# A change to a kernel

A Trainium2 kernel in Tile. Each change is traced through the code before it is run; then its result is given, and at the end why.

## The inputs

From the reference program:

~~~python
D_MODEL = 1024
BATCH = 1
SEQ = 256
DEPTH = 2
HEAD_DIM = 64
D_MIX = D_MODEL
RET_HEADS = 4
GMLP_GROUPS = 4
NSA_HEADS = 8
NSA_KV_HEADS = 2
NSA_GROUP = NSA_HEADS // NSA_KV_HEADS
RET_WIDTH = RET_HEADS * HEAD_DIM
GMLP_WIDTH = GMLP_GROUPS * HEAD_DIM
NSA_WIDTH = NSA_HEADS * HEAD_DIM
KV_WIDTH = NSA_KV_HEADS * HEAD_DIM
N_BRANCH = 3
RET_CHUNK = 128
GMLP_CHUNK = 128
CMP_LEN = 32
CMP_STRIDE = 16
CMP_HIDDEN = 128
SEL_BLOCK = 64
SEL_TOPK = 8
WINDOW = 512
NSA_Q_BLOCK = 64
ROPE_THETA = 10000.0
N_EXPERTS = 16
N_EXPERT_GROUPS = 4
EXPERTS_PER_GROUP = N_EXPERTS // N_EXPERT_GROUPS
EXPERT_TOPK = 2
D_EXPERT = 512
NORM_EPS = 1e-6
NEG_INF = -1e30
FORCE_SCORE = 1e4
IN_SPLITS = (RET_WIDTH, RET_WIDTH, RET_WIDTH, RET_WIDTH, GMLP_WIDTH, GMLP_WIDTH, NSA_WIDTH,
             KV_WIDTH, KV_WIDTH, KV_WIDTH, KV_WIDTH, KV_WIDTH, KV_WIDTH, NSA_HEADS * N_BRANCH)
N_IN = sum(IN_SPLITS)
kernel_name = "hybrid_retention_gmlp_nsa_grouped_moe"
~~~

The reference program's inputs, by name, type and shape:

~~~text
x: float32 [1, 256, 1024]
c: float32 [1, 1024]
positions: int32 [1, 256]
ada_w: float32 [2, 1024, 6144]
ada_b: float32 [2, 6144]
norm_mix_g: float32 [2, 1024]
norm_ffn_g: float32 [2, 1024]
w_in: float32 [2, 1024, 2840]
w_out: float32 [2, 1024, 1024]
ret_norm_g: float32 [2, 4, 64]
gmlp_ln_g: float32 [2, 256]
gmlp_ws: float32 [2, 4, 128, 128]
gmlp_b: float32 [2, 4, 128]
nsa_q_norm_g: float32 [2, 64]
nsa_k_norm_g: float32 [2, 3, 64]
cmp_pe_k: float32 [2, 32, 64]
cmp_pe_v: float32 [2, 32, 64]
cmp_w1_k: float32 [2, 32, 64, 128]
cmp_w2_k: float32 [2, 128, 64]
cmp_w1_v: float32 [2, 32, 64, 128]
cmp_w2_v: float32 [2, 128, 64]
router_w: float32 [1024, 16]
router_b: float32 [16]
moe_w_gate: float32 [2, 16, 1024, 512]
moe_w_up: float32 [2, 16, 1024, 512]
moe_w_down: float32 [2, 16, 512, 1024]
~~~

## The kernel

This version passes the check below. Parts that the changes do not touch are left out, as marked.

~~~python
import contextlib
import numpy as np
import concourse.bass as bass
import concourse.tile as tile
from concourse import mybir
from concourse.masks import make_identity
F32 = mybir.dt.float32
F32R = mybir.dt.float32r
BF16 = mybir.dt.bfloat16
I32 = mybir.dt.int32
AF = mybir.ActivationFunctionType
OP = mybir.AluOpType
AX = mybir.AxisListType
PSUM = bass.MemoryType.PSUM
L = 2
S = 256
NE = 16
CAP = 64
RING = 11
RES = 13
ND = 4
CAB = (((0, 2, 15), (0, 0, 16)), ((2, 4, 4), (0, 2, 8), (2, 4, 15), (0, 0, 16)))
SW = 32
NST = 4
ST0 = 4
HOT = 4
NBIG = 10
CAPS = [CAP] * HOT + [CAP + SW] + [CAP] * (NBIG - HOT - 1) + [SW] * (NE - NBIG)
XGR = (((0, 0, CAP), (1, 64, CAP), (2, 128, CAP), (3, 192, CAP)),
       ((4, 0, CAP), (5, 64, CAP), (6, 128, CAP), ("x", 192, SW)),
       ((7, 0, CAP), (8, 64, CAP), (9, 128, CAP), (10, 192, SW)),
       ((11, 0, SW), (12, 32, SW), (13, 64, SW), (14, 96, SW), (15, 128, SW)))
TB = 1
PEV = ((3,), ())
LK = 2
F1 = True
F2 = False
ENG3 = (mybir.EngineType.PE, mybir.EngineType.Activation, mybir.EngineType.DVE, mybir.EngineType.Pool)
NOVF = 8
OVE = 12
CAB0 = (0, 0)
OFL = True
WARM = (1, 6)
WV = (0, 1, 5)
NPA = ("0011", "0011")
S4P = ("00000000", "01111111")
WP = (3, 3)
TASKV = ((2, 3, 4, 5), (2, 3, 4, 5))
XRA = ((1, 1), (1, 0))
XSV = ((1, 1), (1, 0))
ADB = "D"
LAG = (0, 0, 1, 3)
FIRST = "a0 00 a1 10 a2 20 a3 a4 01 a5 11 a6 21 a7"
RETJ = (0, 1)
EPS = 1e-6
OVF = True
NEG = -1e30
GK = 2.0 * float(np.sqrt(2.0 / np.pi))
TWO_PI = 2.0 * float(np.pi)
C1 = 6.28125
C2 = 0.0019350051879882812
C3 = TWO_PI - C1 - C2
ORDER = ["s3 cmp s5 a01.0 a01.1 a01.2 a01.3 s4 a02.0 a02.1 o1 o0 a02.2 a02.3 a10.0 a10.1 a10.2 a10.3".split(),
         "s0 s1 s2 cmp s3 a11.0 a11.1 s5 a11.2 a11.3 s4 a12.0 a12.1 o1 o0 a12.2 a12.3".split()]
FILL = [["00000000", "00000000", "10101010", "10100000", "00", "21212121", "2222000000000000", 0],
        ["01010101", "01010101", "00000000", "00101010", "00", "10101010", "2222000000000000", 0, "000000000000000000000000"]]
SM = {}
_o = 0
for _n, _w in (("adab", 48), ("gmix", 8), ("gffn", 8), ("pe", 32), ("retg", 2), ("lng", 2),
               ("qkg", 4), ("w2", 128), ("cT", 8)):
    SM[_n] = (_o, _w)
    _o += _w
SMW = _o
def trunk(tc, I, out):
    nc = tc.nc
    P = 128
    V, A, G, T, Y = nc.vector, nc.scalar, nc.gpsimd, nc.tensor, nc.sync
    import contextlib
    ctx = contextlib.ExitStack()
    with ctx:
        cp = ctx.enter_context(tc.tile_pool(name="cp", bufs=1))
        ring = ctx.enter_context(tc.tile_pool(name="ring", bufs=RING))
        ps = ctx.enter_context(tc.tile_pool(name="ps", bufs=8, space=PSUM))
        up = ctx.enter_context(tc.tile_pool(name="up", bufs=1))
        NB = {"b8": 2, "c6": 2, "f4": 3, "t2": 7, "k1": 7, "wh": 5}
        def tl(cls, shape, name, dt=F32):
            return up.tile([P] + shape, dt, tag=cls, name=name, bufs=NB[cls])
        def sml(shape, name, dt=F32, bufs=1):
            return up.tile([P] + shape, dt, tag="s_" + name, name=name, bufs=bufs)
        def bank(tag="W", name="pw"):
            return ps.tile([P, 512], F32, tag=tag if ND else "b", name=name, bufs=(ND if tag == "D" else 8 - ND))
        def slot(src, name="slot"):
            n = src.shape[-1]
            t = ring.tile([P, 2048], F32, tag="slot", name=name)
            Y.dma_start(t[:, :n], src)
            return t
        def slots(src, name="slot"):
            n = src.shape[-1] // 2
            return [slot(src[:, n * i:n * i + n], name) for i in range(2)]
        sm = [cp.tile([P, SMW], F32, name=f"sm{l}") for l in range(L)]
        xT = cp.tile([P, 8, S], F32, name="xT")
        def smv(l, n):
            o, w = SM[n]
            return sm[l][:, o:o + w]
        ident = cp.tile([P, P], F32, name="ident")
        make_identity(nc, ident)
        epsc = cp.tile([P, 3], F32, name="epsc")
        G.memset(epsc[:, 0:1], EPS)
        G.memset(epsc[:, 1:2], 64.0 * EPS)
        G.memset(epsc[:, 2:3], 1.0)
        onesd = cp.tile([P, P], F32, name="onesd")
        G.memset(onesd, 1.0 / 1024)
        def sigm(out, x, scale=-1.0):
            A.activation(out, x, AF.Exp, scale=scale)
            A.activation(out, out, AF.Ln, bias=epsc[:, 2:3])
            A.activation(out, out, AF.Exp, scale=-1.0)
        def gelu(out, x, shape):
            a = tl("t2", shape, "gl")
            A.activation(a, x, AF.Square)
            V.tensor_scalar(a, a, 0.044715, 1.0, op0=OP.mult, op1=OP.add)
            V.tensor_tensor(a, a, x, op=OP.mult)
            sigm(a, a, -GK)
            V.tensor_tensor(out, a, x, op=OP.mult)
        def exp_ln_tables():
            return A.preload_act_table_set("natural_log_exp_and_others")
        exp_ln_tables()
        cb_ = tl("f4", [1024], "cb_")
        A.dma_start(cb_, I["c"].to_broadcast([P, 1024]))
        pi = tl("k1", [S], "pi", I32)
        Y.dma_start(pi, I["pos"].to_broadcast([P, S]))
        fr = cp.tile([P, 2], F32, name="fr")
        Y.dma_start(fr, I["freq"])
        Y.dma_start(xT, I["xT"])
        A.dma_start(sm[0], I["sm"][0])
        sb_ = cp.tile([P, 1024], F32, name="sb_")
        sigm(sb_, cb_)
        V.tensor_tensor(sb_, sb_, cb_, op=OP.mult)
        sT = cp.tile([P, 8], F32, name="sT")
        scol = cp.tile([P, 8, 32], F32, name="scol")
        sel2 = cp.tile([P, 2], F32, name="sel2")
        sigm(sT, smv(0, "cT"))
        V.tensor_tensor(sT, sT, smv(0, "cT"), op=OP.mult)
        V.tensor_copy(scol, sT.unsqueeze(2).to_broadcast([P, 8, 32]))
        for hf in range(2):
            V.tensor_tensor(sel2[:, hf:hf + 1], ident[:, 32 * hf:32 * hf + 1], ident[:, 64 + 32 * hf:65 + 32 * hf], op=OP.add)
        cosT = cp.tile([P, S], F32, name="cosT")
        sinT = cp.tile([P, S], F32, name="sinT")
        ang = tl("k1", [S], "ang")
        V.tensor_copy(ang, pi)
        V.tensor_scalar(ang, ang, fr[:, 0:1], None, op0=OP.mult)
        kf = tl("k1", [S], "kf")
        V.tensor_scalar(kf, ang, 1.0 / TWO_PI, 12582912.0, op0=OP.mult, op1=OP.add)
        V.tensor_scalar(kf, kf, -12582912.0, None, op0=OP.add)
        for cst in (C1, C2, C3):
            V.scalar_tensor_tensor(ang, kf, -cst, ang, op0=OP.mult, op1=OP.add)
        V.tensor_scalar(ang, ang, 3.1415925, -3.1415925, op0=OP.min, op1=OP.max)
        def angles(after):
            with tc.issue_after(after):
                A.activation(sinT, ang, AF.Sin, scale=fr[:, 1:2])
                sin_ = A.activation(cosT, ang, AF.Sin, scale=0.5)
            V.tensor_tensor(cosT, cosT, cosT, op=OP.mult)
            V.tensor_scalar(cosT, cosT, -2.0, 1.0, op0=OP.mult, op1=OP.add)
            with tc.issue_after(sin_.ins):
                return exp_ln_tables()
        mods = [cp.tile([P, 48], F32, name=f"mod{l}") for l in range(L)]
        def load_ada(l, q, s):
            return slots(I["adaw"][l, q, s], "adaslot")
        def ada_half(l, q, k, w):
            d = slice(16 * q + 2 * k, 16 * q + 2 * k + 2)
            mv_, ab_ = mods[l][:, d], smv(l, "adab")[:, d]
            for b in range(2):
                wb = w[:, 1024 * b:1024 * b + 1024]
                V.scalar_tensor_tensor(wb, wb, 1.0, sb_, op0=OP.mult, op1=OP.mult, accum_out=mv_[:, b:b + 1])
            V.tensor_tensor(mv_, mv_, ab_, op=OP.add)
        def ada_tasks(l, v, ws):
            ws = [w for p_ in ws for w in p_]
            if v not in PEV[l]:
                return [lambda k=k: ada_half(l, v // 2, 4 * (v % 2) + k, ws[k]) for k in range(4)]
            st = []
            tag = "W" if v in WV else "D"
            def step(k):
                if k == 0:
                    st.append(bank(tag, "pad"))
                for kk in range(2):
                    for hf in range(2):
                        j = 32 * (2 * kk + hf)
                        T.matmul(st[0][j:j + 32, :], scol[:, 2 * k + kk, :], ws[k][:, 1024 * kk + 512 * hf:1024 * kk + 512 * hf + 512],
                                 start=k == 0, stop=k == 3, skip_group_check=True)
                if k == 3:
                    pc = tl("t2", [512], "pc")
                    A.copy(pc, st[0])
# ... lines 192 to 194 left out
                    V.tensor_tensor(mod(l, v).rearrange("p (h i) -> p h i", h=2), pt[:, :8].rearrange("p (i h) -> p h i", h=2),
                                    smv(l, "adab")[:, 8 * v:8 * v + 8].rearrange("p (h i) -> p h i", h=2), op=OP.add)
            return [lambda k=k: step(k) for k in range(4)]
        def mod(l, v):
            return mods[l][:, v:16:2] if l == 0 and v < 2 else mods[l][:, 8 * v:8 * v + 8]
        def load_s(l, i):
            return slots(I["win4"][l] if i == 5 else I["win"][l, i], "winslot")
        def half(src, i):
            n = src.shape[-1] // 2
            return [slot(src[:, n * i:n * i + n])]
# ... lines 205 to 210 left out
        bo = cp.tile([P, 2, P], F32, name="bo")
# ... lines 212 to 215 left out
        perm = cp.tile([P, P], F32, name="perm")
# ... lines 217 to 220 left out
        kc = cp.tile([P, 16], F32, name="kc")
        capc = cp.tile([P, 16], F32, name="capc")
        identb = cp.tile([P, P], BF16, name="identb")
# ... lines 224 to 228 left out
        trib = cp.tile([P, 2, P], BF16, name="trib")
        V.tensor_copy(trib, tri)
        ub = cp.tile([P, P], BF16, name="ub")
# ... lines 232 to 234 left out
        oneb = cp.tile([P, P], BF16, name="oneb")
        G.memset(oneb, 1.0)
        zb = cp.tile([P, P], BF16, name="zb")
        G.memset(zb, 0.0)
        cm01 = cp.tile([P, 2, 16], F32, name="cm01")
# ... lines 240 to 242 left out
        cmneg = cp.tile([P, 2, 16], F32, name="cmneg")
# ... lines 244 to 246 left out
        hm = cp.tile([P, 4, 2], F32, name="hm")
# ... lines 248 to 252 left out
        iot = cp.tile([P, 2, CAP], F32, name="iot")
# ... lines 254 to 258 left out
        csel = cp.tile([P, 2, 2, 16], F32, name="csel")
# ... lines 260 to 266 left out
        kcr = cp.tile([P, 2, 16], F32, name="kcr")
        G.memset(kcr, 0.0)
        W4 = cp.tile([P, 8, 16], F32, name="W4")
        G.memset(W4, 0.0)
        cu = cp.tile([P, 2, 24], F32, name="cu")
        G.memset(cu, 0.0)
        dec = cp.tile([P, 4, 256], F32, name="dec")
        rw = cp.tile([P, 8, 16], F32, name="rw")
        rb = cp.tile([P, 16], F32, name="rb")
        sel4 = cp.tile([P, 16], F32, name="sel4")
# ... lines 277 to 279 left out
        def tables(after):
            with tc.issue_after(after):
                exp_ln_tables()
        def rms_r(l, src, last=None):
            pm = bank("W", "pm")
            for c in range(8):
                sq = tl("k1", [S], "sq")
                sq_ = A.activation(sq, src[:, c, :], AF.Square)
                T.matmul(pm[:, :S], onesd, sq, start=c == 0, stop=c == 7)
            if last is not None:
                last(sq_.ins)
            r = tl("k1", [S], "r")
            A.activation(r, pm[:, :S], AF.Ln, bias=epsc[:, 0:1])
            A.activation(r, r, AF.Exp, scale=-0.5)
            return r
        def rms(l, gname, vs, vc, src):
            gs = sml([8], "gs", bufs=2)
            V.scalar_tensor_tensor(gs, mod(l, vc), 1.0, smv(l, gname), op0=OP.add, op1=OP.mult)
            r = rms_r(l, src)
            h = tl("b8", [8, S], "h")
            for c in range(8):
                t = tl("k1", [S], "ht")
                V.scalar_tensor_tensor(t, src[:, c, :], gs[:, c:c + 1], r, op0=OP.mult, op1=OP.mult)
                A.activation(h[:, c, :], t, AF.Identity, bias=mod(l, vs)[:, c:c + 1])
            return h
        wc, fl = [0], [0]
        def whl(wv, n):
            hl = tl("wh", [2, 512], "whl", F32R)
            hi, lo = hl[:, 0, :n], hl[:, 1, :n]
            with contextlib.ExitStack() as st:
                for i_ in fence[1:]:
                    st.enter_context(tc.issue_after(i_))
                A.copy(hi, wv)
                wc[0] += 1
                (G if wc[0] % WP[fl[0]] == 0 else V).tensor_tensor(lo, wv, hi.bitcast(F32), op=OP.subtract)
            return hi, lo
        def mm3(o, a, b, start, stop):
            T.matmul(o, a[0], b[0], start=start, stop=False, skip_group_check=True)
            T.matmul(o, a[0], b[1], start=False, stop=False, skip_group_check=True)
            T.matmul(o, a[1], b[0], start=False, stop=stop, skip_group_check=True)
# ... lines 320 to 338 left out
        for l in range(L):
            yy_ = []
            with contextlib.nullcontext():
                for nm in ("yhi", "ylo"):
                    t = ring.tile([P, 8, S], F32R, tag="slot", name=nm)
                    V.tensor_copy(t[:, 0, 0:1], epsc[:, 0:1])
                    yy_.append(t)
            yhi, ylo = yy_
            ld = dict(ld0) if l == 0 else {}
# ... lines 348 to 363 left out
            def fill(n):
                for _ in range(int(n)):
                    if tasks:
                        tasks.pop(0)()
            if True:
                pp = up
# ... lines 370 to 375 left out
                def hchunk(c):
                    if l == 0:
                        ada_half(0, 0, c, a00[c])
                        V.scalar_tensor_tensor(gs[:, c:c + 1], mods[l][:, 2 * c + 1:2 * c + 2], 1.0, smv(l, "gmix")[:, c:c + 1],
                                               op0=OP.add, op1=OP.mult)
                    sh = mod(l, 0)[:, c:c + 1]
                    t = tl("k1", [S], "ht")
                    V.scalar_tensor_tensor(t, xT[:, c, :], gs[:, c:c + 1], r, op0=OP.mult, op1=OP.mult)
                    A.activation(hhi[:, c, :], t, AF.Identity, bias=sh)
                    V.scalar_tensor_tensor(hlo[:, c, :], t, sh, hhi[:, c, :].bitcast(F32), op0=OP.add, op1=OP.subtract)
# ... lines 386 to 388 left out
                def put(k0, n, src):
                    A.copy(yhi[:, k0:k0 + n, :], src)
                    V.tensor_tensor(ylo[:, k0:k0 + n, :], src, yhi[:, k0:k0 + n, :].bitcast(F32), op=OP.subtract)
                qkg = smv(l, "qkg")
                pgs = []
                for i in range(4):
                    t = sml([P], "pg", bufs=3)
                    V.tensor_scalar(t, perm, qkg[:, i:i + 1], None, op0=OP.mult)
                    pgs.append(t)
                wsT = tl("t2", [4, P], "wsT")
                bsv = sml([2, P], "bsv")
                def small_loads(after):
                    with tc.issue_after(after):
                        A.dma_start(wsT, I["ws"][l].rearrange("p (g t) -> p g t", g=4))
                        A.dma_start(bsv, I["bs"][l].rearrange("p (t n) -> p t n", t=2))
                        if l == 0:
                            A.dma_start(dec, I["decay"])
                            A.dma_start(rw, I["rw"])
                            A.dma_start(rb, I["rb"])
                            A.dma_start(sm[1], I["sm"][1])
                    G.affine_select(out=wsT, in_=wsT, compare_op=OP.is_ge,
                                    fill=0.0, base=0, pattern=[[0, 4], [1, P]], channel_multiplier=-1)
                def dz(idx, dst_fn, tag="D"):
                    pz = [bank(tag, "pz") for _ in range(2)]
                    def step(c):
                        w = whl(ld[f"s{idx}"][c // 4][:, 512 * (c % 4):512 * (c % 4) + 512], 512)
                        for t in range(4):
                            d = slice(P * t, P * t + P)
                            mm3(pz[t // 2][:, S * (t % 2):S * (t % 2) + S], (w[0][:, d], w[1][:, d]),
                                (hhi[:, c, :], hlo[:, c, :]), c == 0 and t % 2 == 0, c == 7)
                        if c == 7:
                            for t in range(2):
                                dst_fn(2 * t, pz[t].rearrange("p (u n) -> p u n", u=2))
                    return step
                def tm(idx, n, dst_fn, tag="D"):
                    pz = [bank(tag, "pz") for _ in range(2)]
                    def step(c):
                        w = whl(ld[f"s{idx}"][c // 4][:, n * (c % 4):n * (c % 4) + n], n)
                        for tt in range(2):
                            d = slice(P * tt, P * tt + P)
                            mm3(pz[tt][:, :n], (hhi[:, c, d], hlo[:, c, d]), w, c == 0, c == 7)
                        if c == 7:
                            for tt in range(2):
                                dst_fn(tt, pz[tt])
                    return step
                def run(*steps):
                    for c in range(8):
                        for step in steps:
                            step(c)
# ... lines 438 to 440 left out
                def s0(t, pz):
                    if t == 0:
                        small_loads(A.copy(zkc, pz).ins)
                    else:
                        A.copy(zk, pz)
                        A.activation(sqk, pz, AF.Square)
                qn = tl("f4", [4, S], "qn")
                def s1(t, pz):
                    zq = tl("t2", [2, S], "zq")
                    sqq = tl("t2", [2, S], "sqq")
                    A.copy(zq, pz)
                    A.activation(sqq, pz, AF.Square)
                    rope_norm(pp, zq, sqq, S, 2, qkg[:, 0:1], pgs[0], cosT, sinT, qn[:, t:t + 2, :], 1, epsc[:, 1:2])
                vt = tl("f4", [2, 512], "vt")
                def s2(tag):
                    return tm(2, 512, lambda tt, pz: A.copy(vt[:, tt, :], pz), tag)
                if l:
                    run(dz(0, s0), lambda c: fill(FILL[l][8][c]))
                else:
                    steps = [hchunk, dz(0, s0)] + [dz(1, s1)][:LK] + [s2("W")][:LK - 1]
# ... lines 461 to 468 left out
                E = tl("f4", [2, 16, 2, 16], "E")
# ... lines 470 to 519 left out
                if l or LK < 1:
                    run(dz(1, s1), lambda c: fill(FILL[l][8][8 + c]))
                if l or LK < 2:
                    run(s2("D"), lambda c: fill(FILL[l][8][16 + c]))
                rr = tl("f4", [4, S], "rr")
                def s3(t, pz):
                    zr = tl("t2", [2, S], "zr")
                    A.copy(zr, pz)
                    pr = bank("W", "prr")
                    T.matmul(pr, perm, zr, start=True, stop=True)
                    b_ = tl("t2", [2, S], "zrb")
                    cb = cosT.unsqueeze(1).to_broadcast([P, 2, S])
                    sb = sinT.unsqueeze(1).to_broadcast([P, 2, S])
                    V.tensor_tensor(b_, pr.rearrange("p (t n) -> p t n", t=2), sb, op=OP.mult)
                    V.tensor_tensor(zr, zr, cb, op=OP.mult)
                    V.tensor_tensor(rr[:, t:t + 2, :], zr, b_, op=OP.add)
                run(dz(3, s3), lambda c: fill(FILL[l][0][c]))
                bd = comp()
                gv = tl("t2", [2, 256], "gv")
                gat = sml([2, 24], "gat")
                def s5(tt, pz):
                    sigm(gat[:, tt, :], pz[:, 256:280])
                    gelu(gv[:, tt, :], pz[:, :256], [256])
                run(tm(5, 280, s5), lambda c: fill(FILL[l][1][c]))
                gatv = gat.rearrange("p t (h b) -> p t h b", b=3)
                def cmp_soft():
# ... lines 546 to 566 left out
                def cmp_turn(cs):
                    pct = bank("W", "pct")
                    for qt in range(2):
                        T.transpose(pct[:, P * qt:P * qt + P], cs[:, qt].rearrange("p h n -> p (h n)"), ident)
                    pcT = tl("k1", [S], "pcT")
                    V.tensor_copy(pcT, pct[:, :S])
                    return pcT
                def scores(j):
                    p = tl("c6", [2, 2, 384], "p")
                    for qt in range(2):
# ... lines 577 to 594 left out
                        for g in range(2):
                            for b in range(2):
                                if NPA[l][2 * g + b] == "1":
                                    A.activation(pq[:, g, b, :], pq[:, g, b, :], AF.Copy, scale=su[:, g, b:b + 1])
                                else:
                                    V.tensor_scalar(pq[:, g, b, :], pq[:, g, b, :], su[:, g, b:b + 1], None, op0=OP.mult)
                    return p
                def values(j, p):
                    pT = tl("c6", [2, 2, 384], "pT")
                    pt = bank("W", "ptp")
                    for g in range(2):
                        for b in range(2):
                            T.transpose(pt[:, (2 * g + b) * P:(2 * g + b) * P + P], p[:, g, b, :P], ident)
                    A.copy(pT[:, :, :, 0:P], pt.rearrange("p (g b n) -> p g b n", g=2, b=2))
                    for g in range(2):
                        pt = bank("W", "ptp")
# ... lines 611 to 614 left out
                        if g:
                            A.copy(pT[:, g, :, P:384], pt.rearrange("p (b n) -> p b n", b=2))
                        else:
                            V.tensor_copy(pT[:, g, :, P:384], pt.rearrange("p (b n) -> p b n", b=2))
                    po = bank("W", "po")
                    for b in range(2):
                        for kc in range(2):
                            for g in range(2):
                                T.matmul(po[64 * g:64 * g + 64, P * kc:S],
                                         vt[:, kc, 256 + 128 * b + 64 * g:256 + 128 * b + 64 * g + 64],
                                         pT[:, g, b, S * kc:S + P * kc], start=b == 0 and kc == 0, stop=False,
                                         skip_group_check=True)
                    T.matmul(po[:, :S], bd[:, j].rearrange("p h d -> p (h d)"), pcT, start=False, stop=True,
# ... lines 628 to 655 left out
                def s4(t, pz):
                    if t == 0:
                        e = tl("t2", [2, S], "sge")
                        sigm(e, pz)
                        V.tensor_tensor(e, e, pz, op=OP.mult)
                        V.tensor_tensor(yr, e, yr, op=OP.mult)
                        put(0, 2, yr)
                    else:
                        u = tl("t2", [2, S], "gu")
                        gelu(u, pz, [2, S])
                        V.tensor_tensor(yg, u, yg, op=OP.mult)
                        put(2, 2, yg)
                s4c, s4d = [0], []
                def s4_step(n=1):
                    for _ in range(int(n)):
                        if not s4d:
                            s4d.append(dz(4, s4))
                        s4d[0](s4c[0])
                        fill(FILL[l][2][s4c[0]])
                        s4c[0] += 1
                pj = {0: scores(0)}
                cs = cmp_soft()
                for j in range(4):
# ... lines 679 to 685 left out
                    s4_step(S4P[l][2 * j])
                    values(j, pj.pop(j))
                    fill(FILL[l][5][2 * j + 1])
                    s4_step(S4P[l][2 * j + 1])
# ... lines 690 to 699 left out
                for t in range(2):
# ... lines 701 to 706 left out
                    V.scalar_tensor_tensor(sg[:, t], pg[:, :S].rearrange("p (n m) -> p n m", n=2), smv(l, "lng")[:, t:t + 1],
                                           bsv[:, t, :].unsqueeze(1).to_broadcast([P, 2, P]), op0=OP.mult, op1=OP.add)
                while s4c[0] < 8:
                    s4_step()
                pw = [bank("D", f"pw{i}") for i in range(4)]
                def wsplit(k, hf):
                    return whl(ld[f"o{k // 4}"][k % 4 // 2][:, 1024 * (k % 2) + 512 * hf:1024 * (k % 2) + 512 * hf + 512], 512)
                def wmul(w, k, hf, u, stop):
                    m = 4 * hf + u
                    d = slice(P * u, P * u + P)
                    mm3(pw[m // 2][:, S * (m % 2):S * (m % 2) + S], (w[0][:, d], w[1][:, d]), (yhi[:, k, :], ylo[:, k, :]),
                        k == 4 and u % 2 == 0, stop)
                def wout(k, hf, stop):
                    w = wsplit(k, hf)
                    for u in range(4):
                        wmul(w, k, hf, u, stop)
# ... lines 723 to 729 left out
                ss = sml([2, 2], "ss")
                pts, pl = [], None
                for hf in range(2):
                    for k in (2, 3):
# ... lines 734 to 753 left out
                    for tt in range(2):
# ... lines 755 to 760 left out
                        (V.tensor_copy if XSV[hf][tt] else A.copy)(xs, pt)
                        pts.append(xs)
                    for u in range(4):
                        T.matmul(pq[32 * u:32 * u + 32, :S], rwg[:, 4 * hf + u, :], xT[:, 4 * hf + u, :], start=hf == 0, stop=hf == 1,
# ... lines 765 to 772 left out
def moe(tc, nc, l, env):
    g_ = dict(env)
    I, slots, bank, rms, mod, xT = (g_[k] for k in ("I", "slots", "bank", "rms", "mod", "xT"))
    ident, rw, rb, ub, oneb, zb, iot, W4 = (g_[k] for k in ("ident", "rw", "rb", "ub", "oneb", "zb", "iot", "W4"))
    P = 128
    V, A, G, T, Y = nc.vector, nc.scalar, nc.gpsimd, nc.tensor, nc.sync
    reuse = []
    def kept(mk):
        def f(*a, **kw):
            if not reuse:
                return mk(*a, **kw)
            key = (mk, {"paT": "ppg", "pth": "ppg", "py": "pgx"}.get(a[-1], a[-1])) if mk is bank_ else (mk, a[2] if mk is tl_ else a[1])
            if key not in reuse[0]:
                reuse[0][key] = mk(*a, **kw)
            return reuse[0][key]
        return f
    tl_, sml_, bank_ = g_["tl"], g_["sml"], bank
    tl, sml, bank = kept(tl_), kept(sml_), kept(bank_)
    mp = None
    if True:
        gs2, ss, pts, pl, epsc = (g_[k] for k in ("gs2", "ss", "pts", "pl", "epsc"))
# ... lines 794 to 804 left out
        def fence_(i_, on):
            return tc.issue_after(i_.ins) if on else contextlib.nullcontext()
        late = []
        def tokens():
            for q in range(2):
                for tt in range(2):
                    d = slice(512 * q, 512 * q + 512)
                    xs = pts[2 * q + tt]
                    A.activation(xs, xs, AF.Copy, scale=rt[:, tt:tt + 1])
                    A.copy(hi[:, tt, d], xs)
                    if XRA[q][tt]:
                        G.tensor_tensor(lo[:, tt, d], xs, hi[:, tt, d].bitcast(F32), op=OP.subtract)
                    else:
                        late.append(lambda tt=tt, d=d, xs=xs: V.tensor_tensor(lo[:, tt, d], xs, hi[:, tt, d].bitcast(F32), op=OP.subtract))
        def sm_(shape, nm, dt=F32):
            return sml(shape, nm, dt)
# ... lines 821 to 834 left out
        def wins(x, Wt, nm):
            n = x.shape[1]
            for d in range(1, 4):
                lo_, hi_ = x[:, :, 0:4 - d], x[:, :, d:4]
                V.tensor_tensor(Wt[:, :, d:d + 5 * (3 - d) + 1:5], lo_, hi_, op=OP.is_ge)
                V.tensor_tensor(Wt[:, :, 4 * d:4 * d + 5 * (3 - d) + 1:5], hi_, lo_, op=OP.is_gt)
            o_ = sm_([n, 4], nm)
            V.tensor_reduce(o_, Wt.rearrange("p n (e f) -> p n e f", e=4), axis=AX.X, op=OP.add)
            return o_
# ... lines 844 to 848 left out
        V.tensor_reduce(gsc.rearrange("p t g -> p (t g)"), st, axis=AX.X, op=OP.add)
        V.tensor_scalar(wn, wn, 1.5, None, op0=OP.is_ge)
        wg = wins(gsc, W4[:, 0:2, :], "wg")
        o1 = sm_([2, 16], "o1", BF16)
# ... lines 853 to 913 left out
        def sort():
            kc, capc, cu = g_["kc"], g_["capc"], g_["cu"]
            key = sm_([16], "nf")
            V.scalar_tensor_tensor(key, idn[:, 1, :], 16.0, kc, op0=OP.mult, op1=OP.add)
            V.tensor_scalar(idn[:, 0, :], iot[:, 0, 0:16], -1.0, None, op0=OP.add)
            cmp_ = tl("k1", [16, 16], "cmq")
            V.tensor_tensor(cmp_, key.unsqueeze(1).to_broadcast([P, 16, 16]), key.unsqueeze(2).to_broadcast([P, 16, 16]), op=OP.is_ge)
            rank = sm_([16], "gat")
            V.tensor_reduce(rank, cmp_, axis=AX.X, op=OP.add)
            nd = NE - NST
            oh = tl("k1", [nd, 16], "ohq")
            V.tensor_tensor(oh, rank.unsqueeze(1).to_broadcast([P, nd, 16]), iot[:, 0, 0:nd].unsqueeze(2).to_broadcast([P, nd, 16]),
                            op=OP.is_equal)
            rkP, gP, inP = sm_([2, 16], "rkP"), sm_([2, 16], "gP"), sm_([2, 16], "inP")
            for src, dst in ((idn, inP), (rk, rkP), (gate, gP)):
                for r in range(2):
                    tm = tl("k1", [nd, 16], "tmq")
                    V.tensor_tensor(tm, oh, src[:, r, :].unsqueeze(1).to_broadcast([P, nd, 16]), op=OP.mult)
                    V.tensor_reduce(dst[:, r, NST:], tm, axis=AX.X, op=OP.add)
                if src is idn:
                    idI = sm_([16], "idI", I32)
                    V.tensor_copy(idI[:, NST:], inP[:, 0, NST:])
                V.tensor_copy(dst[:, :, 0:NST], src[:, :, ST0:ST0 + NST])
            rkx = sm_([2], "rkx")
            V.tensor_scalar(rkx, rkP[:, :, HOT], -float(CAP), None, op0=OP.add)
            return rkP, gP, inP, idI, rkx
        def one_hot(r2, w=CAP):
            Pd = tl("k1", [2, 2 * CAP], "Pd")
            for tt in range(2):
                if w == CAP:
                    V.tensor_scalar(Pd[:, tt, :], iot.rearrange("p a s -> p (a s)"), r2[:, tt:tt + 1], None, op0=OP.is_equal)
                else:
                    V.tensor_scalar(Pd[:, tt, :].rearrange("p (q s) -> p q s", s=w), iot[:, 0:1, 0:w].to_broadcast([P, 2 * CAP // w, w]),
                                    r2[:, tt:tt + 1], None, op0=OP.is_equal)
            return Pd
        def scatter_tables(Pd, gt, e):
            pp_ = bank("W", "ppg")
            for tt in range(2):
                T.transpose(pp_[:, P * tt:P * tt + P], Pd[:, tt, :], ident)
            for tt in range(2):
                T.matmul(pp_[:, S:S + 1], Pd[:, tt, :], gt[:, tt, e:e + 1], start=tt == 0, stop=tt == 1)
            pT = tl("k1", [S], "pgT", F32R)
            V.tensor_copy(pT, pp_[:, :S])
            gc = sml([1], "gc", bufs=6)
            V.tensor_copy(gc, pp_[:, S:S + 1])
            return pT, gc
        lastu = [None]
        def up(xg, xs, w1, gu=None, cs=range(8)):
            gu = gu or bank("W", "pgu")
            for c in cs:
                for j in range(2):
                    lastu[0] = T.matmul(gu[64 * j:64 * j + 64, :], xg(c)[:, xs:xs + CAP], w1(c, j), start=c == 0, stop=c == 7,
                             skip_group_check=True).ins
            return gu
        def up_few(xg, xs, w1, gu=None, cs=range(8)):
            gu = gu or bank("W", "pgu")
            for c in cs:
                for t in range(4):
                    wv = w1(c, t // 2).rearrange("p (g k n) -> p g k n", g=2, k=2)[:, :, t % 2, :]
                    lastu[0] = T.matmul(gu[SW * t:SW * t + SW, 0:256], xg(c)[:, xs:xs + SW], wv, start=c == 0, stop=c == 7,
                             skip_group_check=True).ins
            return gu
        def act(gu, n=256):
            a = tl("k1", [n], "a")
            A.activation(a, gu[:, 0:n], AF.Silu)
            V.tensor_tensor(a, a, gu[:, n:2 * n], op=OP.mult)
            return a
        def turn(a):
            pa = bank("W", "paT")
            n = a.shape[-1]
            for ib in range(n // P):
                T.transpose(pa[:, P * ib:P * ib + P], a[:, P * ib:P * ib + P], ident)
            aT = tl("k1", [n // P, P], "aT")
            V.tensor_copy(aT, pa[:, :n].rearrange("p (b n) -> p b n", n=P))
            return aT
        def down(aT, wd, pT, gc, flat=False):
            py = bank("W", "py")
            for fc in range(4):
                j, ib = divmod(fc, 2)
                for hf in range(2):
                    T.matmul(py[64 * hf:64 * hf + 64, :], aT[:, ib, 64 * j:64 * j + 64], wd(fc)[:, 512 * hf:512 * hf + 512],
                             start=fc == 0, stop=fc == 3, skip_group_check=True)
            if flat:
                return flat_parts(py, gc, 512)
            yy = []
            for hf in range(2):
                r_ = slice(64 * hf, 64 * hf + 64)
                y = tl("f4", [512], f"yy{hf}", F32R)
                ya = A.activation(y[0:64, :], py[r_, :], AF.Copy, scale=gc[r_, :])
                V.scalar_tensor_tensor(y[64:128, :], py[r_, :], gc[r_, :], y[0:64, :].bitcast(F32), op0=OP.mult,
                                       op1=OP.subtract)
                yy.append(y)
                last[0] = ya.ins
            return yy
        def flat_parts(py, gc, n):
            yy = [tl("f4", [n], f"yy{i}", F32R) for i in range(2)]
            last[0] = A.activation(yy[0], py[:, :n], AF.Copy, scale=gc).ins
            V.scalar_tensor_tensor(yy[1], py[:, :n], gc, yy[0].bitcast(F32), op0=OP.mult, op1=OP.subtract)
            return yy
        def down_few(aT, wd, pT, gc):
            py = bank("W", "py")
            for fc in range(4):
                for q in range(4):
                    T.matmul(py[SW * q:SW * q + SW, 0:256], aT[:, 0, SW * fc:SW * fc + SW], wd(fc)[:, 256 * q:256 * q + 256],
                             start=fc == 0, stop=fc == 3, skip_group_check=True)
            return flat_parts(py, gc, 256)
        def combine(yy, pT, flat=False):
            for u in range(4) if flat else ():
                for i in range(2):
                    for hf in range(2):
                        db, r_ = 4 * hf + u, slice(64 * hf, 64 * hf + 64)
                        T.matmul(mo[db // 2][:, S * (db % 2):S * (db % 2) + S], yy[i][r_, P * u:P * u + P], pT[r_, :],
                                 start=False, stop=False, skip_group_check=True)
            if flat:
                return
            for db in range(8):
                T.matmul(mo[db // 2][:, S * (db % 2):S * (db % 2) + S], yy[db // 4][:, P * (db % 4):P * (db % 4) + P], pT,
                         start=False, stop=False, skip_group_check=True)
        def combine_few(yy, pT):
            for u in range(2):
                for i in range(2):
                    for q in range(4):
                        r_ = slice(SW * q, SW * q + SW)
                        T.matmul(mo[q][:, S * u:S * u + S], yy[i][r_, P * u:P * u + P], pT[r_, :], start=False, stop=False,
                                 skip_group_check=True)
        def extras():
            cu, capc = g_["cu"], g_["capc"]
            xr = sm_([16], "nf")
            V.scalar_tensor_tensor(xr, inP[:, 1, :], 1.0 / CAP, capc, op0=OP.mult, op1=OP.subtract)
            V.tensor_scalar(xr, xr, 0.5 - 0.5 / CAP, 8388608.0, op0=OP.add, op1=OP.add)
            V.tensor_scalar(xr, xr, -8388608.0, 0.0, op0=OP.add, op1=OP.max)
            V.tensor_copy(cu[:, 0, 8:24], xr)
            for i, d in enumerate((1, 2, 4, 8)):
                V.tensor_tensor(cu[:, 1 - i % 2, 8:24], cu[:, i % 2, 8:24], cu[:, i % 2, 8 - d:24 - d], op=OP.add)
            ce = cu[:, 0, 8:24]
            cmp_ = tl("k1", [NOVF, 16], "ocm")
            V.tensor_tensor(cmp_, ce.unsqueeze(1).to_broadcast([P, NOVF, 16]),
                            iot[:, 0, 0:NOVF].unsqueeze(2).to_broadcast([P, NOVF, 16]), op=OP.is_lt)
            eid = sm_([NOVF], "wg")
            V.tensor_reduce(eid, cmp_, axis=AX.X, op=OP.add)
            ei = sm_([NOVF + 1], "cmx", I32)
            V.tensor_copy(ei[:, NOVF:NOVF + 1], ce[:, 15:16])
            cs = sm_([16], "gat")
            V.tensor_tensor(cs, xr, ce, op=OP.subtract)
            V.tensor_tensor(cs, cs, capc, op=OP.add)
            pm_ = sm_([16], "wn")
            V.tensor_scalar(pm_, iot[:, 0, 0:16], -1.0, None, op0=OP.add)
            oh = tl("k1", [NOVF, 16], "ocm")
            V.tensor_tensor(oh, pm_.unsqueeze(1).to_broadcast([P, NOVF, 16]), eid.unsqueeze(2).to_broadcast([P, NOVF, 16]),
                            op=OP.is_equal)
            V.tensor_tensor(oh, oh, inP[:, 0, :].unsqueeze(1).to_broadcast([P, NOVF, 16]), op=OP.mult)
            ef = sm_([NOVF], "idn")
            V.tensor_reduce(ef, oh, axis=AX.X, op=OP.add)
            V.tensor_copy(ei[:, 0:NOVF], ef)
            return eid, ei, cs
        def overflow(eid, ei, cs):
            n = nc.values_load(ei[0:1, NOVF:NOVF + 1], engines=ENG3, min_val=0, max_val=NOVF)
            def weights(r):
                er = nc.values_load(ei[0:1, r:r + 1], engines=ENG3[3:], min_val=0, max_val=NE - 1)
                wt = tl("f4", [1024], "wov")
                src = I["w1"][l][bass.ds(er, 1)]
                srd = I["wd"][l][bass.ds(er, 1)].rearrange("o p n -> (o p) n")
                def w1(c, j):
                    if j == 0:
                        G.dma_start(wt, src[:, c // 4, :, 1024 * (c % 4):1024 * (c % 4) + 1024].rearrange("o p n -> (o p) n"))
                    return wt[:, 512 * j:512 * j + 512]
                at = [None]
                def wd(fc):
                    if at[0] != fc:
                        G.dma_start(wt, srd[:, 1024 * fc:1024 * fc + 1024])
                        at[0] = fc
                    return wt
                return w1, wd
            def round_(r):
                with tc.If(n > r):
                    if r == 0:
                        reuse.append({})
                    w1, wd = weights(r)
                    oh = sml([16], "st")
                    V.tensor_scalar(oh, iot[:, 0, 0:16], -1.0, eid[:, r:r + 1], op0=OP.add, op1=OP.is_equal)
                    r2 = sml([2], "r2")
                    gs_ = sml([2], "rsu")
                    sc = sml([16], "wn")
                    rks = sml([2, 16], "sel")
                    V.scalar_tensor_tensor(rks, cs.unsqueeze(1).to_broadcast([P, 2, 16]), -float(CAP), rkP, op0=OP.mult, op1=OP.add)
                    for tt in range(2):
                        V.scalar_tensor_tensor(sc, rks[:, tt, :], 1.0, oh, op0=OP.mult, op1=OP.mult, accum_out=r2[:, tt:tt + 1])
                        V.scalar_tensor_tensor(sc, gP[:, tt, :], 1.0, oh, op0=OP.mult, op1=OP.mult, accum_out=gs_[:, tt:tt + 1])
                    V.tensor_scalar(r2, r2, -float(r * CAP), None, op0=OP.add)
                    Pd = one_hot(r2)
                    Pr = tl("k1", [2, 2 * CAP], "Pr", F32R)
                    V.tensor_copy(Pr, Pd)
                    xo = gather_few(Pr)
                    gu = up(lambda c: xo[:, c, :], 0, w1)
                    pT, gc = scatter_tables(Pd, gs_.unsqueeze(2), 0)
                    combine(down(turn(act(gu)), wd, pT, gc, OFL), pT, OFL)
                    if r < NOVF - 1:
                        round_(r + 1)
                    if r == 0:
                        reuse.pop()
            round_(0)
        def group(g, rank_of):
            n = sum(w for _, _, w in XGR[g])
            Pm = tl("t2", [2, n], "Pm", F32R)
            runs = []
            for p, o, w in XGR[g]:
                if runs and w == runs[-1][2] and p == runs[-1][0] + runs[-1][3]:
                    runs[-1][3] += 1
                else:
                    runs.append([p, o, w, 1])
            for tt in range(2):
                for p, o, w, k in runs:
                    V.tensor_tensor(Pm[:, tt, o:o + w * k].rearrange("p (e s) -> p e s", e=k), iot[:, 0:1, 0:w].to_broadcast([P, k, w]),
                                    rank_of(tt, p, k).unsqueeze(2).to_broadcast([P, k, w]), op=OP.is_equal)
            xg = []
            while late:
                late.pop(0)()
            def piece(c0, u):
                if u == 0:
                    xg.append(tl("t2", [2, n], "xg"))
                return xg[c0 // 2], u
            gather(Pm, n, piece)
            return lambda c: xg[c // 2][:, c % 2, :]
        def rank_of(tt, p, k):
            if p == "x":
                return rkx[:, tt:tt + 1]
            return rkP[:, tt, p:p + k]
        last = [None, None, None]
        xgs = group(0, lambda tt, p, k: rk[:, tt, ST0 + p:ST0 + p + k])
        rkP, gP, inP, idI, rkx = sort()
        pend = None
        for g4, members in enumerate(XGR):
            order = sorted(members, key=lambda m: HOT + 0.5 if m[0] == "x" else m[0])
            for k, (p, xo_, w) in enumerate(order):
                e = HOT if p == "x" else p
                few = w == SW
                if p != "x":
                    if e < NST:
                        s1, sd = [I["w1"][l, ST0 + e, i] for i in range(2)], I["wd"][l, ST0 + e]
                    else:
                        er = nc.values_load(idI[0:1, e:e + 1], engines=(mybir.EngineType.SP,), min_val=0, max_val=NE - 1)
                        s1 = I["w1"][l][bass.ds(er, 1)]
                        s1 = [s1[:, i].rearrange("o p n -> (o p) n") for i in range(2)]
                        sd = I["wd"][l][bass.ds(er, 1)].rearrange("o p n -> (o p) n")
                    wa = [t.rearrange("p (c j n) -> p c j n", c=2, j=2) for i in range(2) for t in slots(s1[i], "w1slot")]
                    wb = []
                    for i in range(2):
                        wb.append(tl("wh", [1024], "wd_"))
                        Y.dma_start(wb[i], sd[:, 1024 * i:1024 * i + 1024])
                    w2_ = tl("c6", [2, 1024], "wd2")
                    Y.dma_start(w2_, sd[:, 2048:4096].rearrange("p (f n) -> p f n", f=2))
                    wb += [w2_[:, 0], w2_[:, 1]]
                w1 = lambda c, j, wa=wa: wa[c // 2][:, c % 2, j, :]
                wd = lambda fc, wb=wb: wb[fc]
                up_ = up_few if few else up
                CA, CB = next(x[:2] for x in CAB[l] if e < x[2]) if k else CAB0
                def tables_():
                    if p == "x":
                        return scatter_tables(one_hot(rkx, w), gP, HOT)
                    if e < NST:
                        return scatter_tables(one_hot(rk[:, :, ST0 + e], w), gate, ST0 + e)
                    return scatter_tables(one_hot(rkP[:, :, e], w), gP, e)
                gu = up_(xgs, xo_, w1, None, range(CA)) if CA else None
                if pend:
                    aT = turn(pend[0])
                gu = up_(xgs, xo_, w1, gu, range(CA, CB))
                if pend:
                    (combine_few if pend[4] else combine)((down_few if pend[4] else down)(aT, *pend[1:4]), pend[2])
                pT, gc = tables_()
                gu = up_(xgs, xo_, w1, gu, range(CB, 8))
                pend = (act(gu, 128 if few else 256), wd, pT, gc, few)
                if p != "x":
                    with fence_(rk_, F2):
                        g_["fill"](FILL[l][6][e])
                if e == 0:
                    ovf = extras()
                if k == len(order) - 1 and g4 < 3:
                    xgs = group(g4 + 1, rank_of)
                if e == OVE:
                    overflow(*ovf)
                if e == RES:
                    last[2] = lastu[0]
        combine_few(down_few(turn(pend[0]), *pend[1:4]), pend[2])
        for m in (0, 2, 4, 6, 1, 3, 5, 7):
            b, u = m // 2, m % 2
            last[1] = V.scalar_tensor_tensor(xT[:, m, :], mo[b][:, S * u:S * u + S], mod(l, 5)[:, m:m + 1], xT[:, m, :],
                                   op0=OP.mult, op1=OP.add).ins
        return [last[2]] + last[:2]
def pack(inp):
    f = {k: np.asarray(v) for k, v in inp.items()}
    L = 2
    C = np.ascontiguousarray
    o = {}
    o["xT"] = C(f["x"][0].T.reshape(8, 128, 256).transpose(1, 0, 2))
    o["c"] = C(f["c"].reshape(1, 1024))
    o["pos"] = C(f["positions"].reshape(1, 256))
    fr = np.power(np.float32(10000.0), -np.arange(32, dtype=np.float32) / np.float32(32)).astype(np.float32)
    sg = np.concatenate([-np.ones(32, np.float32), np.ones(32, np.float32)])
    o["freq"] = C(np.stack([np.tile(fr, 4), np.tile(sg, 2)], 1))
    lg = np.log1p(-np.power(2.0, -5.0 - np.arange(4)))
    m = np.arange(128)[:, None]
    n = np.arange(256)[None]
    dec = np.stack([np.where(n >= m, np.exp((n - m) * g), 0.0) for g in lg], 1)
    o["decay"] = C((dec / 8).astype(np.float32))
    blk = [8 * v + i for i in range(8) for v in range(2)] + list(range(16, 48))
    aw = f["ada_w"].transpose(0, 2, 1).reshape(L, 48, 128, 1024)
    aw = np.stack([aw[0, blk], aw[1]])
    aw = C(aw.reshape(L, 3, 4, 4, 128, 1024).transpose(0, 1, 2, 4, 3, 5)).reshape(L, 6, 2, 128, 4096)
    nat = f["ada_w"].reshape(L, 2, 4, 128, 6, 1024).transpose(0, 4, 1, 3, 2, 5).reshape(L, 6, 2, 128, 4096)
    for l in range(L):
        for v in PEV[l]:
            aw[l, v] = nat[l, v]
    o["adaw"] = aw.reshape(L, 3, 4, 128, 4096)
    w = f["w_in"].reshape(L, 8, 128, 2840)
    cols = lambda a, b: list(range(a, b))
    q = []
    for j in range(4):
        q += cols(1536 + 64 * j, 1600 + 64 * j) + cols(1536 + 64 * (4 + j), 1600 + 64 * (4 + j))
    order = [cols(2048, 2304) + cols(2304, 2432) + cols(2560, 2688), q,
             cols(512, 768) + cols(2432, 2560) + cols(2688, 2816), cols(0, 512), cols(768, 1280)]
    o["win"] = C(np.stack([w[..., i].transpose(0, 2, 1, 3) for i in order], 1)).reshape(L, 5, 128, 4096)
    o["win4"] = C(w[..., cols(1280, 1536) + cols(2816, 2840)].transpose(0, 2, 1, 3)).reshape(L, 128, 2240)
    rows = cols(0, 512)
    for j in range(4):
        rows += cols(512 + 64 * j, 576 + 64 * j) + cols(512 + 64 * (4 + j), 576 + 64 * (4 + j))
    o["wout"] = C(f["w_out"][:, rows].reshape(L, 2, 4, 128, 1024).transpose(0, 1, 3, 2, 4)).reshape(L, 2, 128, 4096)
    w1 = np.stack([f["cmp_w1_k"], f["cmp_w1_v"]], 1).reshape(L, 2, 16, 128, 128)
    o["cmpw"] = C(w1.transpose(0, 3, 1, 2, 4)).reshape(L, 128, 4096)
    pe = np.stack([f["cmp_pe_k"], f["cmp_pe_v"]], 1).reshape(L, 2, 16, 128).transpose(0, 3, 1, 2).reshape(L, 128, 32)
    t2 = lambda a: a.reshape(L, 2, 128).transpose(0, 2, 1)
    qk = np.concatenate([f["nsa_q_norm_g"][:, None], f["nsa_k_norm_g"]], 1)
    qk = np.concatenate([qk, qk], 2).transpose(0, 2, 1)
    w2 = np.stack([f["cmp_w2_k"], f["cmp_w2_v"]], 2).reshape(L, 128, 128)
    bs = np.repeat(f["gmlp_b"].reshape(L, 2, 2, 1, 128), 64, 3).reshape(L, 2, 128, 128).transpose(0, 2, 1, 3).reshape(L, 128, 256)
    ws = f["gmlp_ws"].transpose(0, 3, 1, 2).reshape(L, 128, 512)
    col = lambda a: a.reshape(L, -1, 128).transpose(0, 2, 1)
    o["sm"] = C(np.concatenate([np.stack([col(f["ada_b"])[0][:, blk], col(f["ada_b"])[1]]), col(f["norm_mix_g"]), col(f["norm_ffn_g"]), pe,
                                t2(f["ret_norm_g"]), t2(f["gmlp_ln_g"]), qk, w2,
                                np.repeat(f["c"].reshape(1, 8, 128).transpose(0, 2, 1), L, 0)], 2))
    o["bs"] = C(bs)
    o["ws"] = C(ws)
    o["rw"] = C(f["router_w"].reshape(8, 128, 16).transpose(1, 0, 2))
    o["rb"] = C(np.repeat(f["router_b"][None], 128, 0))
    gu = np.stack([f["moe_w_gate"].reshape(L, 16, 8, 128, 2, 256), f["moe_w_up"].reshape(L, 16, 8, 128, 2, 256)], 5)
    o["w1"] = C(gu.reshape(L, 16, 2, 4, 128, 2, 2, 256).transpose(0, 1, 2, 4, 3, 5, 6, 7)).reshape(L, 16, 2, 128, 4096)
    o["wd"] = C(f["moe_w_down"].reshape(L, 16, 4, 128, 1024).transpose(0, 1, 3, 2, 4)).reshape(L, 16, 128, 4096)
    return o
def kernel(**inputs):
    import concourse.bacc as bacc
    from concourse.bass_utils import run_bass_kernel_spmd
    arrays = {f"{n}_dram": a for n, a in pack(inputs).items()}
    nc = bacc.Bacc("TRN2", target_bir_lowering=False, num_devices=1)
    I = {n[:-5]: nc.dram_tensor(n, a.shape, mybir.dt.from_np(a.dtype), kind="ExternalInput").ap() for n, a in arrays.items()}
    out = nc.dram_tensor("out_dram", (128, 8, S), F32, kind="ExternalOutput").ap()
    with tile.TileContext(nc) as tc:
        trunk(tc, I, out)
    r = run_bass_kernel_spmd(nc, [arrays], core_ids=[0])
    o = r.results[0]["out_dram"]
    return np.ascontiguousarray(o.transpose(2, 1, 0)).reshape(1, S, 1024)
~~~

## The check

Each version is built for the chip and then run in the instruction-level simulator with its race detector on. The run must end, and the outputs must be finite and agree with the reference within bounds. A version can fail by a data race, a semaphore race, a deadlock, NaN or inf, wrong values, a read of memory that it has not written, or a refusal by the build. The simulator fills memory that was never written with NaN and refuses most reads of bytes that still belong to an earlier tile. Tile gives a tile its slot at its first write; tiles of one tag take their slots in the order in which the code first writes them, while other ready work may be reordered; a deadlock over slots is found when the kernel is built.

## Change 1, to the kernel above

~~~diff
--- before.py
+++ after.py
@@ -19,7 +19,7 @@
 RING = 11
 RES = 13
 ND = 4
-CAB = (((0, 2, 15), (0, 0, 16)), ((2, 4, 4), (0, 2, 8), (2, 4, 15), (0, 0, 16)))
+LEAD = 2
 SW = 32
 NST = 4
 ST0 = 4
@@ -30,7 +30,6 @@
        ((4, 0, CAP), (5, 64, CAP), (6, 128, CAP), ("x", 192, SW)),
        ((7, 0, CAP), (8, 64, CAP), (9, 128, CAP), (10, 192, SW)),
        ((11, 0, SW), (12, 32, SW), (13, 64, SW), (14, 96, SW), (15, 128, SW)))
-TB = 1
 PEV = ((3,), ())
 LK = 2
 F1 = True
@@ -38,7 +37,6 @@
 ENG3 = (mybir.EngineType.PE, mybir.EngineType.Activation, mybir.EngineType.DVE, mybir.EngineType.Pool)
 NOVF = 8
 OVE = 12
-CAB0 = (0, 0)
 OFL = True
 WARM = (1, 6)
 WV = (0, 1, 5)
@@ -1141,7 +1139,7 @@
         last = [None, None, None]
         xgs = group(0, lambda tt, p, k: rk[:, tt, ST0 + p:ST0 + p + k])
         rkP, gP, inP, idI, rkx = sort()
-        pend = None
+        pend, done = None, []
         for g4, members in enumerate(XGR):
             order = sorted(members, key=lambda m: HOT + 0.5 if m[0] == "x" else m[0])
             for k, (p, xo_, w) in enumerate(order):
@@ -1166,21 +1164,23 @@
                 w1 = lambda c, j, wa=wa: wa[c // 2][:, c % 2, j, :]
                 wd = lambda fc, wb=wb: wb[fc]
                 up_ = up_few if few else up
-                CA, CB = next(x[:2] for x in CAB[l] if e < x[2]) if k else CAB0
                 def tables_():
                     if p == "x":
                         return scatter_tables(one_hot(rkx, w), gP, HOT)
                     if e < NST:
                         return scatter_tables(one_hot(rk[:, :, ST0 + e], w), gate, ST0 + e)
                     return scatter_tables(one_hot(rkP[:, :, e], w), gP, e)
+                CA = LEAD if k else 0
                 gu = up_(xgs, xo_, w1, None, range(CA)) if CA else None
+                if done:
+                    done.pop(0)()
                 if pend:
                     aT = turn(pend[0])
-                gu = up_(xgs, xo_, w1, gu, range(CA, CB))
+                pT, gc = tables_()
                 if pend:
-                    (combine_few if pend[4] else combine)((down_few if pend[4] else down)(aT, *pend[1:4]), pend[2])
-                pT, gc = tables_()
-                gu = up_(xgs, xo_, w1, gu, range(CB, 8))
+                    yy = (down_few if pend[4] else down)(aT, *pend[1:4])
+                    done.append(lambda yy=yy, t=pend[2], few_=pend[4]: (combine_few if few_ else combine)(yy, t))
+                gu = up_(xgs, xo_, w1, gu, range(CA, 8))
                 pend = (act(gu, 128 if few else 256), wd, pT, gc, few)
                 if p != "x":
                     with fence_(rk_, F2):
@@ -1193,6 +1193,7 @@
                     overflow(*ovf)
                 if e == RES:
                     last[2] = lastu[0]
+        done.pop(0)()
         combine_few(down_few(turn(pend[0]), *pend[1:4]), pend[2])
         for m in (0, 2, 4, 6, 1, 3, 5, 7):
             b, u = m // 2, m % 2
~~~

### Trace

1. The diff, hunk by hunk.
- Constants: `CAB`, `CAB0` and `TB` go, and `LEAD = 2` comes. This alters only how many `c` steps of `up` run before other PE work.
- `pend, done = None, []`: a new list of deferred combines.
- Loop body: `CA = LEAD if k else 0`. One deferred combine is popped after the lead matmuls. `tables_()` moves ahead of `down`, and `combine` becomes a lambda pushed on `done`. The remaining `up` is one call over `range(CA, 8)`.
- After the loop: `done.pop(0)()` runs before the last `combine_few`.

2. Are the removed names still used? `CAB` and `CAB0` were read only in the line that the diff deletes. The printed lines show no reader of `TB`. `LEAD` is module level and `CA` is set before its use, so these names resolve.

3. Is the `up` accumulation still whole? For k=0, `CA` is 0, `gu` is None, and `up_(xgs, xo_, w1, None, range(0, 8))` allocates the bank, starts at c==0 and stops at c==7. For k=1, `range(2)` does c=0,1 with start at c=0, and `range(2, 8)` continues into the same `gu`. The transposes and down matmuls in between go to other "W" tiles, hence other banks, so no `first_mm` among them clears bits of `gu`. This closes.

4. Does `done` pair correctly? The first trip (e=0) has no pend and `done` is empty. On the second trip (e=1), `done` is empty, pend holds expert 0, `down` gives yy_0, and combine(0) is pushed. On the third trip combine(0) is popped, then yy_1 is made and combine(1) pushed. The last trip (e=15) pops combine(13) and pushes combine(14). After the loop combine(14) is popped and expert 15 is finished directly. The defaults `yy=yy, t=pend[2], few_=pend[4]` bind at definition, so the later rebinding of `pend` does no harm. Every expert is combined exactly once, "x" included, since it also sets pend.

5. "W" banks: `8 - ND` gives 4. One steady trip has gu (open from the lead to `act`), paT (freed by its copy into aT), ppg (freed by the copies to pT and gc) and py (freed by the two yy writes). The next gu needs one free bank, and paT's is free. No "W" tile is held across trips by the deferral, because the lambda keeps yy and pT, both in SBUF.

6. "f4" in a steady trip: `NB` gives 3 slots. yy_{i-1} takes two tiles in trip i and keeps them until its combine in trip i+1. In trip i+1 the pop precedes `down` in the code, so the two are released before yy_i needs two. The next yy0 can take the third slot, and yy1 waits for a combine that comes earlier in program order. This holds for ordinary trips.

7. "k1" in a steady trip: 7 slots. pT_i now lives from `tables_` in trip i to the pop in trip i+2. Tiles written after it and before that pop are a_i, aT_i, Pd_{i+1}, pT_{i+1} and a_{i+1}, five in all. At e=0 `extras()` adds two "ocm" tiles, which are dead at once, as are a_0 after `turn` and Pd_1 after the transposes. Slots come from the free ones, so trips outside the conditional code fit.

8. What is live when `overflow(*ovf)` is traced? It is called under `if e == OVE`, with OVE = 12, at the end of trip 12. In that trip combine(10) was popped, `down_few` made yy_11 through `flat_parts` (two "f4" tiles `[n]`), and combine(11) was pushed. Combine(11) is popped only in trip 13, after the `overflow` call in the code. So on entry yy_11 holds two of the three "f4" slots. In the old order combine(11) ran in trip 12 before the call, and no yy was pending.

9. What does `overflow` need from "f4"? `weights` makes `wt = tl("f4", [1024], "wov")`. `down(..., OFL)` with `OFL = True` calls `flat_parts(py, gc, 512)`, which makes yy0 and yy1, both "f4". With `reuse.append({})` each name is made once in round 0 and reused in the nested rounds up to r=7. So wov is accessed again in round 1 and later and cannot be released before yy0 and yy1 are first written in round 0. The names "wov", "yy0" and "yy1" therefore need 3 slots at once.

10. Can yy_11 be released first? Its only remaining readers are the matmuls of combine(11), traced after the `tc.If(n > r)` block. An If block is scheduled as one unit, and instructions outside cannot be interleaved with those inside. Combine(11) also writes `mo` after the block's own combine writes the same banks, so it is ordered behind the block. Inside the block wov takes the one free slot and yy0 finds none. yy0 waits for the release of yy_11, which lies behind the block that contains yy0. That is a cycle, independent of the runtime value of `n`, because slots are assigned at build.

11. Does "k1" give the same result? Named "k1" tiles in the block are Pd, Pr, pgT, a and aT, five kept through the rounds. `gather_few` is left out and is not counted. Live across the block are pT_11 (for combine(11)), pT_12 and a_12 (in pend), three tiles. Five plus three is 8 against 7. Before the change pT_11 was already spent, which gave 7 of 7. So there is a second shortage of the same kind.

12. Other places: operand engines and memories are unchanged, with PE writing PSUM and ScalarE and VectorE evacuating it. Tile orders the moved accesses through its tracked dependencies, so the deferral alone raises no race. The sum into `mo` only changes order, as every matmul of the combines has `start=False`.

13. Weighing: the steady loop is sound. The conditional overflow at e=12 asks for three "f4" slots while two belong to a combine issued after it. This is certain on every schedule and is met in the build, before any data moves. The "k1" shortage repeats it. The forecast is a slot deadlock found when the kernel is built.

Verdict before the run: it deadlocks (chance of passing: 4 in 100).

### Result

The version deadlocked.

~~~text
DeadlockException: Deadlock detected!
Tile pg_5033 (needed by I-5034, InstTensorScalarPtr from kernel.py::394) is waiting for a slot of tag 's_pg' of pool 'up' (bufs=3); all of that tag's slots are held by pg_5027, pg_5029, pg_5031.
Tile Pd_3627 (needed by I-3603, BassTileConditionalBlock from kernel.py::1086) is waiting for a slot of tag 'k1' of pool 'up' (bufs=7); only 3 of that tag's slots are held (by a_3587, pgT_3416, pgT_3538), but this control-flow block can't start until as many are free as its body uses.
Tile wd__4619 (needed by I-4620, InstDMACopy from kernel.py::1160) is waiting for a slot of tag 'wh' of pool 'up' (bufs=5); all of that tag's slots are held by wd__3495, wd__3497, wd__4504, wd__4506, wd__4617.
If the tiles on a line above must be live at the same time, raise bufs= for their tag or give some of them another tag.
  line 1269, in kernel: with tile.TileContext(nc) as tc:
~~~

## Trying a fix

Steps 8, 10 and 11 found this fault. The waiting tile `Pd_3627` is needed by the conditional block. Tag 'k1' has 7 slots and the block's five named tiles need 5, while `pgT_3416` (for combine(11)), `pgT_3538` and `a_3587` hold 3. Combine(11) must be traced before `overflow(*ovf)`.

~~~diff
--- before.py
+++ after.py
@@ -1191,4 +1191,6 @@
                     xgs = group(g4 + 1, rank_of)
                 if e == OVE:
+                    while done:
+                        done.pop(0)()
                     overflow(*ovf)
                 if e == RES:
~~~

Draining `done` releases two "f4" tiles and one "k1" tile before the block, leaving 3 and 5 slots free, as many as its printed tiles need. Trip 13 then finds `done` empty and pushes combine(12), so the pop after the loop still has combine(14), and each expert is combined once. The other two waits look like followers of the blocked conditional. The remaining risk is a tile in the left-out `gather` or `gather_few`, or a hidden ordering fault; both seem small. Chance of passing: 90 in 100.

The patched version passed the check.

The run confirms that draining `done` before `overflow(*ovf)` removes the deadlock, and that the other two waits go with it; the patched version was not run on a chip. It cures the fault and gives up the deferral of combine(11) alone. "Combine(11) must be traced before `overflow(*ovf)`" is too strong: the message also offers more slots or another tag.

## Why change 1 failed

The rule is the message's own: a control-flow block cannot start until as many slots are free as its body uses. A tile whose last reader is traced behind the block and is ordered behind it, as combine(11) is here by its writes to `mo`, stays held for the whole of it. In the passing kernel `combine` ran in the same trip, before the call, which left two "k1" tiles held and five slots free.

On a chip. The build stops while the instructions are being ordered, so no program exists and nothing reaches a chip.

The trace in hindsight. The outcome was reached by the right mechanism, a combine traced after the `If`, and step 11's sum 5 + 3 = 8 against 7 is on the tag the message names: the message prints the 3 held and the 7 slots, while the 5 is counted from the code. Step 13 ranks "f4" first and says 'The "k1" shortage repeats it'; the message names `k1` and has no `f4` line. Step 10's "yy0 finds none" inside the block is not how it stops: the block itself never starts. Step 7's "Pd_1 after the transposes" is false: the gate matmul with `Pd[:, tt, :], gt[:, tt, e:e + 1]` reads it afterwards. The pass of the patched version with two held shows that the body fits in five, so the left-out `gather_few` adds none. The "f4" shortage, 3 needed and 1 free by count, was not run alone; the patched version drains it too.

To carry over. When a change defers the last reader of a tile past a later point in the code, list every tile it holds across each control-flow block, such as a `tc.If`, traced in between, and compare the free slots of each tag with the number the block's body uses.
